# A change to a kernel

A Trainium2 kernel in Tile. Each change is traced through the code before it is run; then its result is given, and at the end why.

## The inputs

From the reference program:

~~~python
D_MODEL = 1024
BATCH = 1
SEQ = 1024
DEPTH = 1
HG_EXPAND = 128
HG_HEADS = D_MODEL // HG_EXPAND
HG_DK = HG_EXPAND
HG_DV = D_MODEL // HG_HEADS
HG_QK = HG_HEADS * HG_DK
HG_WIDTH = HG_HEADS * HG_DV
HG_CHUNK = 64
RET_HEADS = D_MODEL // 256
RET_DK = D_MODEL // RET_HEADS
RET_DV = 2 * RET_DK
RET_QK = RET_HEADS * RET_DK
RET_WIDTH = RET_HEADS * RET_DV
RET_CHUNK = 128
ROPE_BASE = 10000.0
D_FF = 4 * D_MODEL
DEEPNORM_ALPHA = (2 * DEPTH) ** 0.25
DEEPNORM_BETA = (8 * DEPTH) ** -0.25
LN_EPS = 1e-5
HEAD_NORM_EPS = 1e-6
ADA_SCALE = 0.1
IN_SIZES = (HG_QK, HG_QK, HG_WIDTH, HG_WIDTH,
            RET_QK, RET_QK, RET_WIDTH, RET_WIDTH,
            D_MODEL, D_MODEL)
IN_WIDTH = sum(IN_SIZES)
kernel_name = "hgrn2_retention_gated_hybrid_deepnorm_adaln"
_drawn_inputs = setup_inputs
def setup_inputs(seed: int = 0) -> dict:
    key = jax.random.key(seed)
    ks = jax.random.split(key, 20)
    f32 = jnp.float32
    def nrm(k, shape, scale):
        return jax.random.normal(k, shape, f32) * scale
    x = nrm(ks[0], (BATCH, SEQ, D_MODEL), 1.0)
    c = nrm(ks[1], (BATCH, D_MODEL), 1.0)
    positions = jnp.broadcast_to(jnp.arange(SEQ, dtype=jnp.int32), (BATCH, SEQ))
    lb_logits = nrm(ks[2], (DEPTH, HG_QK), 0.5)
    w_ada = nrm(ks[3], (DEPTH, D_MODEL, 6 * D_MODEL), ADA_SCALE * D_MODEL ** -0.5)
    b_ada = nrm(ks[4], (DEPTH, 6 * D_MODEL), 0.01)
    w_in = nrm(ks[5], (DEPTH, D_MODEL, IN_WIDTH), D_MODEL ** -0.5)
    w_pa = nrm(ks[6], (DEPTH, HG_WIDTH, D_MODEL), HG_WIDTH ** -0.5)
    w_pb = nrm(ks[7], (DEPTH, RET_WIDTH, D_MODEL), RET_WIDTH ** -0.5)
    w_o = nrm(ks[8], (DEPTH, D_MODEL, D_MODEL), DEEPNORM_BETA * D_MODEL ** -0.5)
    ln1_g = 1.0 + nrm(ks[9], (DEPTH, D_MODEL), 0.02)
    ln1_b = nrm(ks[10], (DEPTH, D_MODEL), 0.02)
    w_up = nrm(ks[11], (DEPTH, D_MODEL, D_FF), D_MODEL ** -0.5)
    b_up = nrm(ks[12], (DEPTH, D_FF), 0.02)
    w_down = nrm(ks[13], (DEPTH, D_FF, D_MODEL), DEEPNORM_BETA * D_FF ** -0.5)
    b_down = nrm(ks[14], (DEPTH, D_MODEL), 0.02)
    ln2_g = 1.0 + nrm(ks[15], (DEPTH, D_MODEL), 0.02)
    ln2_b = nrm(ks[16], (DEPTH, D_MODEL), 0.02)
    return {"x": x, "c": c, "positions": positions, "lb_logits": lb_logits,
            "w_ada": w_ada, "b_ada": b_ada, "w_in": w_in, "w_pa": w_pa, "w_pb": w_pb,
            "w_o": w_o, "ln1_g": ln1_g, "ln1_b": ln1_b, "w_up": w_up, "b_up": b_up,
            "w_down": w_down, "b_down": b_down, "ln2_g": ln2_g, "ln2_b": ln2_b}
def setup_inputs(seed=0):
    import zlib
    import numpy as np
    out = dict(_drawn_inputs(seed))
    spreads = {}
    factors = {'b_ada': 4.632,
     'ln1_g': 2.721,
     'ln1_b': 2.771,
     'b_up': 4.681,
     'b_down': 18.06,
     'ln2_g': 8.215,
     'ln2_b': 8.181}
    for name, (base, spread) in spreads.items():
        noise = np.random.default_rng([zlib.crc32(name.encode()), seed]).standard_normal(out[name].shape)
        drawn = base * np.exp(spread * noise) if base else spread * noise
        out[name] = __import__('jax').numpy.asarray(drawn.astype(out[name].dtype))
    for name, factor in factors.items():
        out[name] = (out[name] * factor).astype(out[name].dtype)
    return out
~~~

## The kernel

This version passes the check below. Parts that the changes do not touch are left out, as marked.

~~~python
import math
from contextlib import ExitStack
from itertools import chain, islice
import numpy as np
import concourse.bass as bass
import concourse.tile as tile
from concourse import mybir
F32 = mybir.dt.float32
F32R = mybir.dt.float32r
I32 = mybir.dt.int32
U8 = mybir.dt.uint8
AF = mybir.ActivationFunctionType
ALU = mybir.AluOpType
PSUM = bass.MemoryType.PSUM
DRAM = bass.MemoryType.DRAM
P = 128
T = 1024
D = 1024
KT = D // P
HH = 8
RH = 4
DFF = 4 * D
FT = DFF // P
ALPHA = 2.0 ** 0.25
LN_EPS = 1e-5
HEAD_EPS = 1e-6
C_HQ, C_HF, C_HI, C_HG = 0, 1024, 2048, 3072
C_RQ, C_RK, C_RV, C_RG = 4096, 5120, 6144, 8192
C_GA, C_GB = 10240, 11264
B_ADA, B_C, B_G1, B_B1, B_UP, B_LB = 0, 48, 56, 64, 72, 104
N_ROWS = 112
S_SHIFT1, S_SCALE1, S_GATE1, S_SHIFT2, S_SCALE2, S_GATE2 = range(6)
K_ID, K_CAUSAL, K_THETA, K_VSC, K_OSC = 0, 128, 256, 257, 289
N_CONST = 321
DOWN_TAIL = 8
N_LARGE = 14
H_SIZES = (2, 8, 32)
N_MASK = P + 64 + 3 * 384
ADA_WITH = (1, 2)
ADA_AT = (3, 5, 7, 9, 20, 22, 24, 26, 40, 43, 58, 61)
ROT_AT = (13, 17, 21)
# ... lines 42 to 48 stand in the diff
H_STEPS = 9
def constants():
    c = np.zeros((P, N_CONST), np.float32)
    c[:, K_ID:K_ID + P] = np.eye(P, dtype=np.float32)
    j = np.arange(P)[:, None]
    i = np.arange(P)[None, :]
    c[:, K_CAUSAL:K_CAUSAL + P] = (i >= j).astype(np.float32)
    lin = np.arange(P, dtype=np.float32) * np.float32(1.0 / (P - 1))
    lin[-1] = 1.0
    c[:, K_THETA] = (10000.0 ** (-lin.astype(np.float64))).astype(np.float32)
    lg = np.log1p(-np.exp2(np.float32(-5.0) - np.arange(RH, dtype=np.float32))).astype(np.float32)
    for h in range(RH):
        for n in range(T // P):
            t = n * P + np.arange(P)
            c[:, K_VSC + h * 8 + n] = np.exp(float(lg[h]) * (512 - t)) / 16.0
            c[:, K_OSC + h * 8 + n] = np.exp(float(lg[h]) * (t - 512))
    m = np.zeros((P, N_MASK), np.uint8)
    m[:, :P] = np.eye(P, dtype=np.float32)
    r = np.arange(64)[None, :]
    m[:, P:P + 64] = (j % 2 == 0) & (j // 2 == r)
    for n, s in enumerate(H_SIZES):
        half, quad = j // s % 4, j // (4 * s) == r // (2 * s)
        for i, f in enumerate((r // s % 2 * 2, 1, 0)):
            o = P + 64 + 384 * n + 128 * i
            m[:, o:o + 64] = m[:, o + 64:o + 128] = (half == f) & quad
    return c, m
def weave(a, b, na, nb):
    da = db = False
    ia = ib = 0
    while not (da and db):
        if not da and (db or ia * nb <= ib * na):
            ia += 1
            da = next(a, a) is a
        elif not db:
            ib += 1
            db = next(b, b) is b
def mix(*parts):
    order = sorted((a + (b - a) * (i + 0.5) / n, j) for j, (g, n, a, b) in enumerate(parts) for i in range(n))
    for _, j in order:
        next(parts[j][0], None)
def drain(g):
    for _ in g:
        pass
LINE = 256
class Pool:
    def __init__(self, pool):
        self.pool = pool
    def tile(self, shape, dtype=F32, **kw):
        n, size = math.prod(shape[1:]), 1 if dtype == U8 else 4
        full = -(-n * size // LINE) * LINE // size
        if full == n:
            return self.pool.tile(list(shape), dtype, **kw)
        t = self.pool.tile([shape[0], full], dtype, **kw)[:, :n]
        return t if len(shape) == 2 else t.rearrange("p (a b) -> p a b", a=shape[1])
class Trunk:
# ... lines 104 to 126 left out
    def e2(self, dt=F32):
        return self.xp.tile([P, 512], dt, tag="e", bufs=N_SMALL, name=self.uid("e"))
    def e4(self, dt=F32):
        return self.xp.tile([P, T], dt, tag="fk", bufs=4, name=self.uid("fk"))
# ... lines 131 to 139 left out
    def mm3(self, out, wh, wl, uh, ul, start, stop, more=False):
        mm = self.nc.tensor.matmul
        r = mm(out, wh, uh, start=start, stop=False, skip_group_check=more)
        mm(out, wh, ul, start=False, stop=False, skip_group_check=more)
        return r, mm(out, wl, uh, start=False, stop=stop, skip_group_check=more)
# ... lines 145 to 191 left out
    def specs_R(self, groups, extra):
        V = self.nc.vector
        flat = lambda a: a.rearrange("p (a b) -> p a b", a=4)
        lo, up = slice(0, 512), slice(512, 1024)
# ... lines 196 to 266 left out
    def _split_to(self, n):
        while self.w_split < min(n, len(self.w_tiles)):
# ... lines 269 to 287 left out
            elif place == "R":
                hi, lo = (self.wr.tile([P, 1024], F32R, tag="raw", bufs=4, name=self.uid("wr")) for _ in (0, 1))
            else:
                hi = self.wp.tile([P, 1024], F32R, tag="wh", bufs=3, name=self.uid("wh"))
                lo = self.wp.tile([P, 1024], F32R, tag="wl", bufs=3, name=self.uid("wl"))
# ... lines 293 to 296 left out
    def W(self, key, k=8, ahead=2):
        assert self.w_tiles[self.w_next][1] == key, (self.w_tiles[self.w_next][1], key)
        place = self.w_tiles[self.w_next][2]
        self._split_to(self.w_next + 1 + ahead)
        r = self.w_done.pop(self.w_next)
        self.w_next += 1
        if place in ("raw", "s"):
            return r
        hi, lo = r
        v = (lambda x: x.rearrange("p (k c) -> p k c", k=k))
        return v(hi), v(lo)
    def dense_T(self, wh, wl, half, rhs=None, tag="d"):
        rhs = rhs or self.ublk
        pd = self.ps(tag)
        for k in range(KT):
            uh, ul = rhs(k, half)
            self.mm3(pd, wh[:, k], wl[:, k], uh, ul, k == 0, k == KT - 1)
        return pd
# ... lines 315 to 320 left out
    def combos(self, Bf, tp):
# ... lines 322 to 328 left out
        yield from self.combine("T1", t1)
# ... lines 330 to 336 left out
        yield from self.combine("T2", t2)
        yield from self.combine("T3", t3)
        yield from self.combine("T4", t4)
    def product(self, pd, key, name, cb, first):
        wh, wl = self.W(key + (name,), ahead=4)
        uh, ul = self.cb[cb]
        for k in range(4):
            self.mm3(pd, wh[:, k], wl[:, k], uh[:, k], ul[:, k], first and k == 0, k == 3, more=not first)
    def et(self):
        return self.ev.tile([P, 512], F32, tag="e", bufs=self.e_bufs, name=self.uid("e"))
    def keep(self, src):
        t = self.et()
        self.nc.scalar.activation(t, src, AF.Copy)
        return t
    def seven(self, groups):
# ... lines 352 to 354 left out
        for g, (key, use) in enumerate(groups):
            def put(m, half, bank, kept):
                t = self.et()
                V.tensor_tensor(t, bank, kept, op=ALU.add)
# ... lines 359 to 380 left out
    def seven_rows(self, groups):
        V = self.nc.vector
        def product(banks, key, name, cb, first):
            uh, ul = self.cb[cb]
            for k in range(4):
                while self.w_tiles[self.w_next][1][0] == "ada":
                    self.ada_sum(*self.w_tiles[self.w_next][1][1:])
                wh, wl = (a.rearrange("p a b -> p (a b)") for a in self.W(key + (name, k), ahead=4))
                for tt in range(4):
                    ts = slice(tt * P, tt * P + P)
                    self.mm3(banks[tt], uh[:, k, ts], ul[:, k, ts], wh, wl, first and k == 0, k == 3, more=not first)
        def put(m, half, banks, kept):
            for tt in range(4):
                V.tensor_tensor(kept[tt], kept[tt], banks[tt], op=ALU.add)
                use(m, half, tt, kept[tt], False)
# ... lines 396 to 425 left out
    def use_rows(self, dst, silu):
        def use(m, half, tt, src, bank):
            n = 4 * half + tt
            t = src
            if silu:
                t = self.et()
                self.nc.scalar.activation(t, src, AF.Sigmoid)
                self.nc.vector.tensor_tensor(t, t, src, op=ALU.mult)
            elif bank:
# ... lines 435 to 437 left out
    def consts(self):
# ... lines 439 to 460 left out
        sg = self.small[:, 24:32]
        nc.scalar.activation(sg, c, AF.Sigmoid)
        self.cond = self.small[:, 32:40]
        nc.vector.tensor_tensor(self.cond, c, sg, op=ALU.mult)
# ... lines 465 to 478 left out
    def forget_bound(self):
# ... lines 480 to 484 left out
        self.lb = self.small[:, 56:64]
        nc.vector.tensor_tensor(self.lb, e, e, op=ALU.subtract)
        self.omlb = self.small[:, 64:72]
        nc.vector.tensor_scalar(self.omlb, self.lb, -1.0, 1.0, op0=ALU.mult, op1=ALU.add)
# ... lines 489 to 500 left out
    def start(self):
# ... lines 502 to 512 left out
        for gi, (k0, nk) in enumerate(groups):
# ... lines 514 to 524 left out
            elif gi == 4:
# ... lines 526 to 543 left out
        def turn(k, hf):
# ... lines 545 to 550 left out
            nc.scalar.activation(u, pt, AF.Identity,
                                 scale=self.mod[:, S_SCALE1 * 8 + k:S_SCALE1 * 8 + k + 1],
                                 bias=self.mod[:, S_SHIFT1 * 8 + k:S_SHIFT1 * 8 + k + 1])
            uh, ul = self.ublk(k, hf)
            self.split(uh, ul, u)
        combos = self.combos(Bf, self.wp)
        ada(0)
        turn(0, 0)
        turn(0, 1)
        wt = [self.W(("gb", 0, 0), ahead=0), self.W(("gb", 0, 1), ahead=0), self.W(("gb", 1, 0), ahead=0)]
        banks = [[self.ps("d"), self.ps("d")], [self.ps("d"), self.ps("a")], [self.ps("a"), self.ps("b")]]
        ada(1)
        done = 1
        for k in range(KT):
            if done + 1 < len(groups) and where[k][1] == 0 and where[k][0] + 2 > done:
                done += 1
                ada(done)
            for hf in (0, 1):
                if k + 1 < KT:
                    turn(k + 1, hf)
                if k == KT - 1:
                    break
                for (wh, wl), bk in zip(wt, banks):
                    self.mm3(bk[hf], wh[:, k], wl[:, k], *self.ublk(k, hf), k == 0, False)
            if k >= 4 and k < 7:
                next(combos)
        for j, ((wh, wl), bk) in enumerate(zip(wt, banks)):
            for hf in (0, 1):
                self.mm3(bk[hf], wh[:, k], wl[:, k], *self.ublk(k, hf), False, True)
            if j == 0:
                self._split_to(self.w_next + 1)
        self.forget_bound()
        self.tc.keep_in_program_order(nc.sync.dma_start(self.b12_d, Bf["B12"].rearrange("p k t -> p (k t)")))
        return banks, combos
    def start_end(self, banks, combos):
        nc = self.nc
        nc.gpsimd.dma_start(self.mask8, self.i["k_mask"])
        for m in range(4):
            if m == 3:
                wh, wl = self.W(("gb", 1, 1))
                banks.append([])
            for hf in (0, 1):
                if m == 3:
                    banks[3].append(self.dense_T(wh, wl, hf))
                sg = self.wp.tile([P, 512], F32, tag="gate", bufs=2, name=self.uid("gate"))
                nc.scalar.activation(sg, banks[m][hf], AF.Sigmoid)
                nc.gpsimd.dma_start(self.gb_d[m][:, hf * 512:hf * 512 + 512], sg)
        drain(combos)
    def use_gate(self, dst, silu):
        def use(m, half, src, bank):
            nc = self.nc
            t = self.et()
            nc.scalar.activation(t, src, AF.Sigmoid)
            if silu:
# ... lines 605 to 627 stand in the diff
            nc.gpsimd.dma_start(self.f_d[h][:, sl], f)
            nc.gpsimd.dma_start(self.k_d[h][:, sl], t)
        return use
    def use_turned(self, dst):
        kept = {}
        def use(m, half, src, bank):
            if m == 0:
                kept[half] = src
                return
            V = self.nc.vector
            sl = slice(half * 512, half * 512 + 512)
            pe, po = kept[half], src
            cos, sin = self.cos[:, sl], self.sin[:, sl]
            t = [self.et() for _ in range(3)]
            V.tensor_tensor(t[0], pe, cos, op=ALU.mult)
            V.tensor_tensor(t[1], pe, sin, op=ALU.mult)
            V.tensor_tensor(t[2], po, sin, op=ALU.mult)
            V.tensor_tensor(t[0], t[0], t[2], op=ALU.subtract)
            V.tensor_tensor(pe, po, cos, op=ALU.mult)
            V.tensor_tensor(t[1], t[1], pe, op=ALU.add)
            for e in (0, 1):
                self.nc.gpsimd.dma_start(dst[e * P:(e + 1) * P, sl], t[e])
        return use
    def reload(self):
        t = self.ut(F32)
# ... lines 653 to 662 stand in the diff
                yield from self.h_dense(p)
    def h_load(self, p, hd):
        nc = self.nc
        h = 2 * p + hd
        s = self.hst.setdefault(p, [dict(), dict()])[hd]
        s["q"], s["f"], s["k"] = self.hq[hd], self.e4(), self.e4()
# ... lines 669 to 698 stand in the diff
            s["v"] = v
        c0 = p % 2 * 256
        self.nc.sync.dma_start(v, self.hi_d[p // 2][:, c0:c0 + 256].rearrange("(t p) c -> p t c", p=P))
    def h_levels(self, p, hd):
        nc = self.nc
        h = 2 * p + hd
        s = self.hst[p][hd]
        q, f, k = s["q"], s["f"], s["k"]
        S = [self.hS[(2 * h + hf) % len(self.hS)] for hf in (0, 1)]
        V = nc.vector
        fv = f.rearrange("p (b two) -> p two b", two=2)
        V.tensor_tensor(q[:, 2], q[:, 1], fv[:, 1], op=ALU.mult)
        yield
        for bk in range(4):
            pa = self.ps("a", (P, 384)).rearrange("p (c b w) -> p c b w", c=2, w=3)
            for c in (0, 1):
                n = 2 * bk + c
                nc.tensor.matmul(pa[:, c].rearrange("p b w -> p w b"), k[:, n * P:(n + 1) * P], q[:, :, n * 64:(n + 1) * 64], start=True, stop=True)
            Sv = S[bk // 2][:, bk % 2 * 2:bk % 2 * 2 + 2, :].rearrange("p c (b two) -> p c b two", two=2)
            mk = self.mask8[:, :P].rearrange("p (b two) -> p b two", two=2).unsqueeze(1).to_broadcast([P, 2, 64, 2])
            V.copy_predicated(Sv, mk, pa[:, :, :, 0:2])
            V.copy_predicated(Sv[:, :, :, 1], self.mask8[:, P:P + 64].unsqueeze(1).to_broadcast([P, 2, 64]), pa[:, :, :, 2])
            if bk == 1:
                yield
        X = self.hX
        qp = X[:, 0]
        V.tensor_tensor(qp.rearrange("p (b two) -> p two b", two=2), q[:, 0::2],
                        fv[:, 0].unsqueeze(1).to_broadcast([P, 2, T // 2]), op=ALU.mult)
        ke = k.rearrange("p (b two) -> p two b", two=2)[:, 0]
        V.tensor_tensor(ke, ke, fv[:, 1], op=ALU.mult)
        Dt = self.hD[hd]
        V.tensor_tensor(Dt, fv[:, 0], fv[:, 1], op=ALU.mult)
        for ln, sz in enumerate(H_SIZES):
            B = T // (4 * sz)
            Xv = X.rearrange("p w (b f s) -> p w f b s", f=4, s=sz)
            kv = k.rearrange("p (b f s) -> p f b s", f=4, s=sz)
            Dv = Dt.rearrange("p (b f) -> p f b", f=4)
            D2 = self.xp.tile([P, 2 * B], F32, tag=f"D{2 * ln + 1}", bufs=1, name=self.uid("D"))
            last = sz == H_SIZES[-1]
            D4 = self.xp.tile([P, B], F32, tag=f"D{2 * ln + 2}", bufs=2 if last else 1, name=self.uid("D"))
            by = lambda d, *sh: (d if len(sh) == 2 else d.unsqueeze(1).to_broadcast([P, 2, B])).unsqueeze(len(sh)).to_broadcast([P, *sh])
            V.tensor_tensor(Xv[:, 1, 2], Xv[:, 0, 3], by(Dv[:, 2], B, sz), op=ALU.mult)
            V.tensor_tensor(Xv[:, 1, 1::2], Xv[:, :, 2], by(Dv[:, 1], 2, B, sz), op=ALU.mult)
            D2v = D2.rearrange("p (b two) -> p two b", two=2)
            V.tensor_tensor(D2v, Dv[:, 0::2], Dv[:, 1::2], op=ALU.mult)
            V.tensor_tensor(D4, D2v[:, 0], D2v[:, 1], op=ALU.mult)
            yield
            for bk in range(4):
                pa = self.ps("a", (P, 384))
                for c in (0, 1):
                    n = 2 * bk + c
                    mv = X[:, :, n * P:(n + 1) * P].rearrange("p w (b r) -> p b w r", r=4 * sz)[:, :, :, sz:]
                    nc.tensor.matmul(pa[:, c * 192:(c + 1) * 192].rearrange("p (b w r) -> p b w r", w=2, r=3 * sz),
                                     k[:, n * P:(n + 1) * P], mv, start=True, stop=True)
                pv = pa.rearrange("p (b w r s) -> p b w r s", w=2, r=3, s=sz)
                Sv = S[bk // 2][:, bk % 2 * 2:bk % 2 * 2 + 2, :].rearrange("p c (b f s) -> p (c b) f s", f=4, s=sz)
                if sz == 32 and p == 3:
                    qv = pv.rearrange("p b w r s -> p b (w r) s")
                    for r0, dst, src in ((0, slice(1, 2), slice(0, 1)), (64, slice(3, 4), slice(2, 3)), (32, slice(2, 4), slice(1, 5, 3)),
                                         (0, slice(2, 4), slice(3, 6, 2))):
# ... lines 759 to 762 left out
                for j, (dst, src) in enumerate(((Sv[:, :, 1::2], pv[:, :, 0, 0::2]), (Sv[:, :, 2:4], pv[:, :, :, 1]),
                                                (Sv[:, :, 2:4], pv[:, :, 1, 0::2]))):
                    o = P + 64 + 384 * ln + 128 * j
                    V.copy_predicated(dst, self.mask8[:, o:o + 128].rearrange("p (b two s) -> p b two s", two=2, s=sz), src)
# ... lines 767 to 770 left out
            if last:
                Q = s["Q"] = [self.e2() for _ in (0, 1)]
                for hf in (0, 1):
                    bs = slice(hf * B // 2, hf * B // 2 + B // 2)
# ... lines 775 to 784 left out
    def h_states(self, p, hd):
        nc = self.nc
        h = 2 * p + hd
        s = self.hst[p][hd]
        k, v, Q, S, Dt = s["k"], s["v"], s["Q"], s["S"], s["D"]
        def turned(hf):
            g = self.e2()
            nc.sync.dma_start(g, self.hg_d[h][:, hf * 512:hf * 512 + 512])
            pb = self.ps("b")
            for c in range(4):
                cs = slice(hf * 512 + c * P, hf * 512 + c * P + P)
                nc.tensor.transpose(pb[:, c * P:(c + 1) * P], k[:, cs], self.ident)
            kt = self.e2()
# ... lines 798 to 801 left out
        yield
        for hf in (0, 1):
            g, kt = nxt
            ob, sq = (self.e2().rearrange("p (c e) -> p c e", c=4) for _ in (0, 1))
            ms = self.xp.tile([P, 4], F32, tag="ms", bufs=2, name=self.uid("ms"))
            for c in range(4):
                n = 4 * hf + c
                vn = v[:, n, hd * P:(hd + 1) * P]
                po = self.ps("c", (P, P))
                if n > 0:
                    nc.tensor.matmul(po, Q[hf][:, c * P:(c + 1) * P], state, start=True, stop=False)
                nc.tensor.matmul(po, S[hf][:, c, :], vn, start=n == 0, stop=True)
                nc.scalar.activation(ob[:, c, :], po, AF.Copy)
                nc.scalar.activation(sq[:, c, :], ob[:, c, :], AF.Square, accum_out=ms[:, c:c + 1])
                if n < 7:
                    pu = self.ps("c", (P, P))
                    nc.tensor.matmul(pu, kt[:, c * P:(c + 1) * P], vn, start=True, stop=True)
                    ns = self.xp.tile([P, P], F32, tag="st", bufs=2, name=self.uid("st"))
                    if n == 0:
                        nc.vector.tensor_copy(ns, pu)
                    else:
                        nc.vector.scalar_tensor_tensor(ns, state, Dt[:, n:n + 1], pu, op0=ALU.mult, op1=ALU.add)
                    state = ns
                if n == 2:
                    nxt = turned(1)
                if c == 3:
                    nc.vector.tensor_scalar(ms, ms, 1.0 / P, HEAD_EPS, op0=ALU.mult, op1=ALU.add)
                    rs = self.xp.tile([P, 4], F32, tag="rs", bufs=2, name=self.uid("rs"))
                    nc.gpsimd.tensor_tensor(rs, ms, self.mhalf[:, :4], op=ALU.pow)
                    self.later(H_DEFER[h // 7][0], lambda ob=ob, rs=rs, hf=hf, g=g: self.h_scale(h, hf, ob, rs, g))
                yield
    def h_scale(self, h, hf, ob, rs, g):
        for c in range(4):
            r = self.nc.scalar.activation(ob[:, c, :], ob[:, c, :], AF.Copy, scale=rs[:, c:c + 1])
            if c == 0:
                self.tc.keep_in_program_order(r)
        self.later(H_DEFER[h // 7][1], lambda: self.h_out(h, hf, ob, g))
    def h_out(self, h, hf, ob, g):
        nc = self.nc
        pb = self.ps("b")
        for c in range(4):
            r = nc.tensor.transpose(pb[:, c * P:(c + 1) * P], ob[:, c, :], self.ident)
            if c == 0:
                self.tc.keep_in_program_order(r)
        ot = self.e2()
        nc.vector.tensor_tensor(ot, pb, g, op=ALU.mult)
        nc.gpsimd.dma_start(self.oh_d[h][:, hf * 512:hf * 512 + 512], ot)
    def h_stream(self):
        states = iter(())
        for h in range(HH + 1):
            p, hd = divmod(h, 2)
            levels = self.h_levels(p, hd) if h < HH else iter(())
            if hd == 1 and p < 3:
                self.h_values(p + 1)
# ... lines 856 to 862 stand in the diff
            assert next(levels, None) is None
            if h < HH:
                states = self.h_states(p, hd)
        while self.pend:
            self.tick()
            yield
    def gate_proj(self, what, dst, ms):
        nc = self.nc
        for m in ms:
            wh, wl = self.W((what, m // 2, m % 2))
            for hf in (0, 1):
                pd = self.dense_T(wh, wl, hf)
                sg = self.e2()
                nc.scalar.activation(sg, pd, AF.Sigmoid)
                nc.gpsimd.dma_start(dst[m][:, hf * 512:hf * 512 + 512], sg)
                yield
    def h_merge(self):
        nc = self.nc
        o = []
        for e in range(KT):
            t = self.wr.tile([P, 1024], F32, tag="raw", bufs=4, name=self.uid("ohr"))
            nc.sync.dma_start(t, self.oh_d[e])
            o.append(self.ut(k=2))
            self.split(o[e][:, 0], o[e][:, 1], t)
        yield
        rhs = lambda k, half: (o[k][:, 0, half * 512:half * 512 + 512], o[k][:, 1, half * 512:half * 512 + 512])
        for m in range(KT):
            wh, wl = self.W(("pa", m // 2, m % 2))
            for hf in (0, 1):
                sl = slice(hf * 512, hf * 512 + 512)
                sg = self.e2()
                nc.sync.dma_start(sg, self.ga_d[m][:, sl])
                pd = self.dense_T(wh, wl, hf, rhs)
                nc.vector.tensor_tensor(sg, pd, sg, op=ALU.mult)
                nc.gpsimd.dma_start(self.y1_d[m][:, sl], sg)
                yield
    def rotary(self):
        nc = self.nc
        V = nc.vector
        MAG = 12582912.0
        TWO_PI = 2.0 * math.pi
        def parts(v, bits):
            out = []
            for b in bits:
                if b is None:
                    out.append(float(np.float32(v)))
                    break
                q = 2.0 ** (math.floor(math.log2(abs(v))) + 1 - b)
                h = math.floor(v / q) * q
                out.append(h)
                v -= h
            return out
        p2 = parts(TWO_PI, (9, 9, 11, None))
        c16 = math.remainder(65536.0, TWO_PI)
        q16 = parts(abs(c16), (8, 8, None))
        sgn = 1.0 if c16 > 0 else -1.0
        W = 256
# ... lines 920 to 924 left out
        for s in range(T // W):
            cs = slice(s * W, (s + 1) * W)
            pi = self.rp.tile([P, W], I32, tag="rot_i", bufs=1, name=self.uid("rot"))
            nc.sync.dma_start(pi, self.i["positions"][0:1, cs].to_broadcast([P, W]))
            a, m, y, n = (self.rp.tile([P, W], F32, tag="rot_" + c, bufs=1, name=self.uid("rot")) for c in "amyn")
# ... lines 930 to 943 left out
            nc.scalar.activation(y, a, AF.Sin, scale=0.5)
# ... lines 945 to 947 left out
    def r_qk(self, h):
# ... lines 949 to 952 left out
        for hf in (0, 1):
            sl = slice(hf * 512, hf * 512 + 512)
            q, k = ([self.e2() for _ in (0, 1)] for _ in (0, 1))
            for t, d in ((q, self.rq_d), (k, self.rk_d)):
                for e in (0, 1):
                    nc.sync.dma_start(t[e], d[h][e * P:(e + 1) * P, sl])
# ... lines 959 to 975 left out
    def r_scores(self, h, q, k):
# ... lines 977 to 979 left out
        for c in range(4):
            cs = slice(c * P, (c + 1) * P)
# ... lines 982 to 986 left out
        sf = self.e2().rearrange("p (c i) -> p c i", c=4)
        nc.vector.tensor_tensor(sf, pa.rearrange("p (c i) -> p c i", c=4),
                                self.cst[:, K_CAUSAL:K_CAUSAL + P].unsqueeze(1).to_broadcast([P, 4, P]), op=ALU.mult)
        sh, sl = (self.e2(F32R).rearrange("p (c i) -> p c i", c=4) for _ in (0, 1))
        self.split(sh, sl, sf)
        self.rst[h].setdefault("s", []).append((sh, sl))
# ... lines 993 to 995 left out
    def r_v(self, h, n):
        nc = self.nc
        hi, lo = self.e2(F32R), self.e2(F32R)
# ... lines 999 to 1001 left out
        nc.scalar.activation(hi, t, AF.Copy, scale=sc)
        nc.vector.scalar_tensor_tensor(lo, t, sc, hi.bitcast(F32), op0=ALU.mult, op1=ALU.subtract)
        return hi, lo
    def r_head(self, h, banks="ccb"):
# ... lines 1006 to 1015 left out
        for n in range(8):
            g = self.e2()
# ... lines 1018 to 1022 left out
            cs = slice(c * P, (c + 1) * P)
            ns = None
            if n < 7:
                kh, kl = st["kn"][n // 2]
                ns = []
                for e in (0, 1):
                    es = slice(e * P, (e + 1) * P)
                    for i, (l, r) in enumerate(((kh, vh), (kl, vh), (kh, vl))):
                        mm(G[e], l[:, n % 2, es], r, start=n == 0 and i == 0, stop=i == 2, skip_group_check=n > 0)
                    gg = self.e4(F32R)
# ... lines 1033 to 1036 left out
            sh, sl = st["s"][hf]
            pairs = [(sh[:, c, :], vh), (sl[:, c, :], vh), (sh[:, c, :], vl)]
# ... lines 1039 to 1046 left out
            nc.scalar.activation(of[n], po, AF.Copy, scale=self.cst[:, K_OSC + h * 8 + n:K_OSC + h * 8 + n + 1])
# ... lines 1048 to 1050 left out
    def r_heads(self):
        for h in range(2, RH):
            yield from self.r_head(h)
# ... lines 1054 to 1056 left out
    def r_fill(self):
        yield from self.h_merge()
        self.os = [self.r_merge_in(1, e) for e in range(4)]
    def r_norm(self, h, n, of, g):
# ... lines 1061 to 1068 left out
        nc.scalar.activation(of, of, AF.Copy, scale=rs)
        self.later(3, lambda: self.r_out(h, n, of))
    def r_out(self, h, n, of):
# ... lines 1072 to 1075 left out
        ot = self.e2().rearrange("p (e t) -> p e t", e=4)
        nc.scalar.activation(ot, pb.rearrange("p (e t) -> p e t", e=4), AF.Copy)
        nc.gpsimd.dma_start(self.or_d[h].rearrange("(e p) t -> p e t", p=P)[:, :, n * P:(n + 1) * P], ot)
    def ada_sum(self, sec, g):
        raws = self.W(("ada", sec, g), ahead=4)
        acc = self.e2()[:, :256] if self.ap is None else self.ap.tile([P, 256], F32, tag="adacc", bufs=4, name=self.uid("acc"))
# ... lines 1082 to 1084 left out
    def ada_sums(self):
        pr = None
        for n, (acc, sec, g) in enumerate(self.acc):
            if n % 2 == 0:
                pr = self.ps("a")
            pn = pr[:, n % 2 * 256:n % 2 * 256 + 256]
# ... lines 1091 to 1095 left out
    def ada_row(self, acc, sec, g, pr):
        nc = self.nc
        nc.tensor.matmul(pr, self.ones, acc, start=True, stop=True)
        br = (self.et() if self.ap else self.e2())[:1, :256]
        nc.sync.dma_start(br, self.i["b_ada"][0:1, sec * D + 256 * g:sec * D + 256 * g + 256])
        nc.vector.scalar_tensor_tensor(br, pr, 1.0, br, op0=ALU.add, op1=ALU.add)
# ... lines 1102 to 1108 left out
    def r_merge_acc(self, h, mp, os, halves, key, ahead):
        nc, V = self.nc, self.nc.vector
        wh, wl = self.W(key, k=4, ahead=ahead)
        for j in (0, 1):
            m = 2 * mp + j
            ms = slice(j * P, (j + 1) * P)
            for hf in halves:
                sl = slice(hf * 512, hf * 512 + 512)
                if h == RH - 1:
                    gb = self.e2()
                    nc.sync.dma_start(gb, self.gb_d[m][:, sl])
                    y1 = self.e2()
                    nc.sync.dma_start(y1, self.y1_d[m][:, sl])
                pd = self.ps("d")
                for e in range(4):
                    self.mm3(pd, wh[:, e, ms], wl[:, e, ms], os[e][0][:, sl], os[e][1][:, sl], e == 0, e == 3)
                if h == 0:
                    t = self.e2()
                    nc.scalar.activation(t, pd, AF.Copy)
# ... lines 1128 to 1131 left out
                V.tensor_tensor(ya, ya, pd, op=ALU.add)
# ... lines 1133 to 1135 left out
    def r_first(self):
        os = [self.r_merge_in(0, e) for e in range(4)]
        for mp in range(4):
            yield from self.r_merge_acc(0, mp, os, (0, 1), ("pb", 0, mp, 0), 2)
# ... lines 1140 to 1150 left out
    def out_proj(self):
# ... lines 1152 to 1161 left out
        def coefs():
            AB = op.tile([P, 16], F32, name="u2AB")
            A, B = AB[:, 0:8], AB[:, 8:16]
# ... lines 1165 to 1170 left out
            for j in range(2):
                js = slice(j * 512, j * 512 + 512)
# ... lines 1173 to 1179 left out
        def y_parts(t):
            yh = self.wp.tile([P, 8, P], F32R, tag="wh", bufs=3, name=self.uid("yh"))
            yl = self.wp.tile([P, 8, P], F32R, tag="wl", bufs=3, name=self.uid("yl"))
            for q in (0, 1):
                ks = slice(4 * q, 4 * q + 4)
# ... lines 1185 to 1187 left out
        for t in range(8):
# ... lines 1189 to 1194 left out
            for ch in (0, 1):
                cs = slice(ch * 512, ch * 512 + 512)
# ... lines 1197 to 1205 left out
            nc.scalar.activation(z, z, AF.Identity, scale=rs, bias=nm)
# ... lines 1207 to 1216 left out
    def out_second(self, t, z, A, B, RA, RB):
        nc, V = self.nc, self.nc.vector
        hf, tl = t // 4, t % 4
        ts = slice(tl * P, (tl + 1) * P)
# ... lines 1221 to 1223 left out
        for q in (0, 1):
# ... lines 1225 to 1227 left out
            for k in range(4):
                kk = 4 * q + k
                nc.scalar.activation(self.u2f[f"B{q + 1}{hf + 1}"][:, k, ts], pt[:, k * P:(k + 1) * P], AF.Identity,
                                     scale=A[:, kk:kk + 1], bias=B[:, kk:kk + 1])
# ... lines 1232 to 1237 left out
        elif t > 3:
            next(self.u2, None)
    def second_parts(self, hf):
        for q in (0, 1):
            b = f"B{q + 1}{hf + 1}"
            yield from self.combine(b, self.u2f[b])
    def keep_h(self, j, name, t):
        self.nc.gpsimd.dma_start(self.h_d[j][name], t)
    def use_square(self, j, tile, last):
        V = self.nc.vector
        h = {}
        def use(m, half, src, bank):
# ... lines 1250 to 1252 left out
            nc.scalar.activation(t, src, AF.Relu, bias=self.cols[:, B_UP + i:B_UP + i + 1])
# ... lines 1254 to 1262 left out
            elif name == "L22":
# ... lines 1264 to 1276 left out
    def up_plain(self):
        wt = [self.W(("up", 0, t)) for t in (0, 1)]
        use = self.use_square(0, self.rt, (1, 1))
        for half in (0, 1):
            for m in (0, 1):
                use(m, half, self.dense_T(*wt[m], half), True)
    def down_seven(self):
# ... lines 1284 to 1300 left out
        def prepare(n):
# ... lines 1302 to 1305 left out
            if p == 0 and s < 4:
                raws[j] = self.W(("dn", s, j))
# ... lines 1308 to 1311 left out
            elif right == "R11":
                src = r[0][:, 0]
            elif right == "T1":
                src = self.t1 = tmp()
                V.tensor_tensor(src, r[0][:, 512:], r[0][:, :512], op=ALU.subtract)
            elif right == "T2":
                src = T2[j]
                V.tensor_tensor(src, r[1], self.t1, op=ALU.subtract)
            elif right == "R22":
                src = r[0][:, 512:]
                V.tensor_tensor(T2[j], r[0][:, :512], T2[j], op=ALU.subtract)
            elif right == "T3":
# ... lines 1324 to 1331 left out
        def multiply(n, tts, last):
# ... lines 1333 to 1335 left out
            for tt in tts:
                ts = slice(tt * P, tt * P + P)
# ... lines 1338 to 1341 left out
        lo, up = slice(0, 512), slice(512, 1024)
# ... lines 1343 to 1350 left out
        def second_part(t):
            mv, rs = self.norm_stats(stats[:, t])
            for cs in (lo, up):
                z = rows[t][:, cs]
                V.scalar_tensor_tensor(z, z, mv[:, 0:1], consts["lg"][:, cs], op0=ALU.subtract, op1=ALU.mult)
                V.scalar_tensor_tensor(z, z, rs, consts["lb"][:, cs], op0=ALU.mult, op1=ALU.add)
# ... lines 1357 to 1367 left out
        for n, (s, j, p) in enumerate(seq):
            if n + AHEAD < len(seq):
                prepare(n + AHEAD)
            if n == 4:
                for name, ap in (("g2", self.g_d[S_GATE2]), ("lg", i["ln2_g"]), ("lb", i["ln2_b"])):
# ... lines 1373 to 1382 left out
                continue
            multiply(n, range(4), j == J - 1)
            if j < J - 1:
                continue
            for tt in range(4):
                X, Y = banks["X"][tt], banks["Y"][tt]
                if (s, p) == (0, 0):
                    keep(Y, tt, lo)
                elif (s, p) == (0, 1):
                    add(X, tt, lo)
                    later.append(lambda tt=tt: first_part(tt, lo))
                elif (s, p) == (1, 0):
                    keep(Y, 4 + tt, up)
                elif (s, p) == (1, 1):
                    keep(X, tt, up)
                elif s == 2:
                    add(X, 4 + tt, up)
                    later.append(lambda tt=tt: first_part(4 + tt, up))
                elif s == 3:
                    add(Y, tt, up)
                    later.append(lambda tt=tt: first_part(tt, up))
            if s == 3:
                later += [lambda tt=tt: second_part(tt) for tt in range(4)]
def build(ctx, tc, ins, out):
    k = Trunk(ctx, tc, ins, out)
    k.pool("edge", "right").pool.tile([P, 24], F32, name="edge")
    k.up = k.pool("u", "left")
    k.cp = k.pool("const", "left")
    k.wr = k.pool("raw", "left")
    k.psum = k.pool("psum", space=PSUM)
    k.dp = k.pool("dram", space=DRAM)
    dt = lambda name, n, rows=P: [k.dp.tile([rows, T], F32, name=f"{name}{j}") for j in range(n)]
    k.oh_d, k.hg_d = dt("oh_d", HH), dt("hg_d", HH)
    k.v_d, k.rg_d = ([k.dp.tile([T, 512], F32, name=f"{c}_d{h}") for h in range(RH)] for c in ("v", "rg"))
    k.hi_d = [k.dp.tile([T, 512], F32, name=f"hi_d{h}") for h in (0, 1)]
    k.or_d = dt("or_d", RH, 512)
    k.q_d, k.f_d, k.k_d = dt("q_d", HH), dt("f_d", HH), dt("k_d", HH)
    k.rq_d, k.rk_d = dt("rq_d", RH, 256), dt("rk_d", RH, 256)
    k.ga_d, k.gb_d, k.y1_d = dt("ga_d", KT), dt("gb_d", KT), dt("y1_d", KT)
    k.h_d = [{c: k.dp.tile([P, 512], F32, name=f"h_d{j}{c}") for c in ("L11", "L12", "L22", "S1", "S2", "S3", "S4")}
             for j in range(FT // 2)]
    k.yb_d = [[k.dp.tile([P, 2048], F32, name=f"yb_d{a}{b}") for b in (0, 1)] for a in (0, 1)]
    k.b12_d = k.dp.tile([P, 2048], F32, name="b12_d")
    k.z2_d = [k.dp.tile([P, D], F32, name=f"z2_d{t}") for t in range(8)]
    k.g_d = {s: k.dp.tile([1, D], F32, name=f"g_d{s}") for s in (S_GATE1, S_GATE2)}
    w_in = ins["w_in"]
    light = []
    for j in range(4):
        light.append((("hg", j), C_HG + 256 * j, k.use_gate(lambda m, j=j: k.hg_d[2 * j + m], True)))
        light.append((("ga", j), C_GA + 256 * j, k.use_gate(lambda m, j=j: k.ga_d[2 * j + m], False)))
    kept = light[:3]
    del light[:3]
    for h in range(RH):
        kept.append((("rq", h), C_RQ + 256 * h, k.use_turned(k.rq_d[h])))
        if h < RH - 1:
# ... lines 1438 to 1444 stand in the diff
    for p in (p for p in range(4) if p not in H_SEVEN):
        plain.append(k.in_turn(*(k.spec_T(w_in, 0, c0 + 256 * p, (c, p)) for c, c0 in (("hq", C_HQ), ("hf", C_HF)))))
    ada = []
    for s, g in ADA_ORDER:
        c0 = s * D + 256 * g
        pcs = [ins["w_ada"][512 * i:512 * i + 512, c0:c0 + 256].rearrange("(k p) c -> p k c", p=P) for i in (0, 1)]
        ada.append((pcs, [(("ada", s, g), "raw", None)]))
    for h in range(RH):
        if h == 1:
            for m in range(4):
                plain.append(k.spec_T(ins["w_pa"], 0, 256 * m, ("pa", m)))
        for hv in (0, 1) if h == RH - 1 else (0,):
            for mp in range(4):
                w = ins["w_pb"][512 * h:512 * h + 512, 256 * mp:256 * mp + 256].rearrange("(k p) c -> p k c", p=P)
                plain.append(k.spec_1(w, ("pb", h, mp, hv)))
                if h in ADA_WITH and mp % 2 == 1:
                    plain.append(ada.pop())
                if h == RH - 1:
                    kk = 4 * hv + mp
                    plain.append(k.spec_1(ins["w_o"][kk * P:(kk + 1) * P, :], ("wo", kk), "R" if kk == 6 else "w" if kk == 7 else "U"))
    plain.append(k.spec_T(ins["w_up"], 0, 0, ("up", 0)))
    ups = [(("up", j), k.use_square(j, k.rt, (1, 0))) for j in range(1, 16)]
    rest = k.specs_S([(ins["w_up"], 256 * key[1], key, False) for key, _ in ups])
    wd = ins["w_down"]
    two = lambda j, cs: wd[256 * j:256 * j + 256, cs].rearrange("(k p) c -> p k c", p=P)
    lo, up = slice(0, 512), slice(512, 1024)
    for st in range(4):
        for j in range(FT // 2):
            pcs = {0: [two(j, lo)],
                   1: [wd[256 * j:256 * j + P, :], wd[256 * j + P:256 * j + 256, up]],
                   2: [two(j, up)],
                   3: [wd[256 * j + P:256 * j + 256, :]]}[st]
            rest.append((pcs, [(("dn", st, j), "raw", None)]))
    rows = [(("hi", 0), k.use_rows(k.hi_d, False))]
    rows += [(("rv", g), k.use_rows(k.v_d[2 * g:2 * g + 2], False)) for g in (0, 1)]
    rows += [(("rg", g), k.use_rows(k.rg_d[2 * g:2 * g + 2], True)) for g in (0, 1)]
    sevens = k.specs_R([(w_in, {"hi": C_HI, "rv": C_RV, "rg": C_RG}[key[0]] + 1024 * key[1], key) for key, _ in rows],
                       [(ADA_AT[j], spec) for j, spec in enumerate(ada)])
    sevens += k.specs_S([(w_in, c0, key, key[0] in ("rq", "rk")) for key, c0, _ in kept])
    k.build_stream([first, sevens, plain, rest], {("gb", 2, 0): 1})
    with ExitStack() as sb:
        with ExitStack() as sx:
            k.wp = k.pool("w0", "left", sx)
            with ExitStack() as s:
                k.st = k.pool("start", "right", s)
                begun = k.start()
            k.sp = k.pool("s", "right", sb)
            k.w_phase = 1
            k.start_end(*begun)
        with ExitStack() as se:
            k.ev = k.pool("ev", "left", se)
            k.e_bufs = 12
            k.rp = k.pool("rot", "left", se)
            k.cos = k.rp.tile([P, T], F32, name="cos")
# ... lines 1499 to 1505 left out
            weave(k.seven([(key, use) for key, _, use in kept]), turns, 12, 2)
    k.hst, k.rst = {}, {}
# ... lines 1508 to 1510 left out
    with ExitStack() as s:
# ... lines 1512 to 1522 left out
        hq = [k.up.tile([P, 2048], F32, tag="U", bufs=N_LARGE, name=f"hq{j}") for j in (0, 1)]
        k.hq = [t[:, :1536].rearrange("p (w b) -> p w b", w=3) for t in hq]
        k.hD = [t[:, 1536:] for t in hq]
        k.hv = [k.ut(F32, 8) for _ in (0, 1)]
        for hd in (0, 1):
            k.h_load(0, hd)
            if hd == 0:
# ... lines 1530 to 1534 left out
        nf, n = 8 * (4 - len(H_SEVEN)), 9 * H_STEPS
        mix((rec, n - 4, 4, n), (k.h_fill(), nf, 4, H_FILL), (pb, 16, H_FILL, PB_END), (r1, R1_N, R1_AT, n))
# ... lines 1537 to 1544 left out
        for h in range(1, RH):
            os, k.os = k.os, []
            for hv in ((0,), (1,)) if h == RH - 1 else ((0, 1),):
                for mp in range(4):
# ... lines 1549 to 1555 left out
                    if h == RH - 1:
                        k.wo.append(k.W(("wo", 4 * hv[0] + mp), k=1, ahead=0 if final else 2))
# ... lines 1558 to 1587 left out
def kernel(**inputs):
    import concourse.bacc as bacc
    from concourse.bass_utils import run_bass_kernel_spmd
# ... lines 1591 to 1610 left out
~~~

## The check

Each version is built for the chip and then run in the instruction-level simulator with its race detector on. The run must end, and the outputs must be finite and agree with the reference within bounds. A version can fail by a data race, a semaphore race, a deadlock, NaN or inf, wrong values, a read of memory that it has not written, or a refusal by the build. The simulator fills memory that was never written with NaN and refuses most reads of bytes that still belong to an earlier tile. Tile gives a tile its slot at its first write; tiles of one tag take their slots in the order in which the code first writes them, while other ready work may be reordered; a deadlock over slots is found when the kernel is built.

## Change 1, to the kernel above

~~~diff
--- before.py
+++ after.py
@@ -42,7 +42,7 @@
 N_SMALL = 15
 H_SEVEN = (0,)
 GB_N, H_LOAD = 5, 5
-H_FILL = 63
+H_FILL = 56
 PB_END, R1_N, R1_AT = 85, 3, 72
 ADA_ORDER = [(s, g) for s in (S_GATE2, S_GATE1, S_SCALE2, S_SHIFT2) for g in range(4)]
 H_DEFER = ((1, 2), (2, 3))
@@ -605,23 +605,23 @@
                 nc.vector.tensor_tensor(t, t, src, op=ALU.mult)
             nc.gpsimd.dma_start(dst(m)[:, half * 512:half * 512 + 512], t)
         return use
-    def use_query(self, p):
+    def use_query(self, p, tile):
         def use(m, half, src, bank):
             nc = self.nc
             h = 2 * p + m
-            sg, t = self.et(), self.et()
+            sg, t = tile(), tile()
             nc.scalar.activation(sg, src, AF.Sigmoid)
             pr, sr = (a.rearrange("p (b two) -> p two b", two=2) for a in (src, sg))
             tv = t.rearrange("p (two b) -> p two b", two=2)
             nc.vector.scalar_tensor_tensor(tv, pr, self.omlb[:, h:h + 1], sr, op0=ALU.mult, op1=ALU.mult)
             nc.gpsimd.dma_start(self.q_d[h].rearrange("p (w b) -> p w b", w=2)[:, :, half * 256:half * 256 + 256], tv)
         return use
-    def use_forget(self, p):
+    def use_forget(self, p, tile):
         def use(m, half, src, bank):
             nc = self.nc
             h = 2 * p + m
             sl = slice(half * 512, half * 512 + 512)
-            f, t = self.et(), self.et()
+            f, t = tile(), tile()
             nc.scalar.activation(f, src, AF.Sigmoid)
             nc.scalar.activation(t, src, AF.Sigmoid, scale=-1.0)
             nc.scalar.activation(f, f, AF.Identity, scale=self.omlb[:, h:h + 1], bias=self.lb[:, h:h + 1])
@@ -653,10 +653,13 @@
         self.nc.sync.dma_start(t.rearrange("p k t -> p (k t)"), self.b12_d)
         yield from self.combine("B12", t)
     def h_dense(self, p):
-        self.hst.setdefault(p, [dict(), dict()])
+        uses = {"hq": self.use_query(p, self.e2), "hf": self.use_forget(p, self.e2)}
         for hd in (0, 1):
             for what in ("hq", "hf"):
-                yield from self.h_cols(p, what, hd)
+                wh, wl = self.W((what, p, hd))
+                for hf in (0, 1):
+                    uses[what](hd, hf, self.dense_T(wh, wl, hf), True)
+                    yield
     def h_fill(self):
         for p in range(4):
             if p not in H_SEVEN:
@@ -669,30 +672,6 @@
         nc.sync.dma_start(s["q"][:, 0:2], self.q_d[h].rearrange("p (w b) -> p w b", w=2))
         nc.sync.dma_start(s["f"], self.f_d[h])
         nc.sync.dma_start(s["k"], self.k_d[h])
-    def h_cols(self, p, what, hd):
-        nc = self.nc
-        h = 2 * p + hd
-        s = self.hst[p][hd]
-        wh, wl = self.W((what, p, hd))
-        if what == "hq":
-            s["q"] = self.hq[hd]
-        elif what == "hf":
-            s["f"], s["k"] = self.e4(), self.e4()
-        for hf in (0, 1):
-            sl = slice(hf * 512, hf * 512 + 512)
-            pd = self.dense_T(wh, wl, hf)
-            if what == "hf":
-                nc.scalar.activation(s["f"][:, sl], pd, AF.Sigmoid)
-                nc.scalar.activation(s["k"][:, sl], pd, AF.Sigmoid, scale=-1.0)
-                nc.scalar.activation(s["f"][:, sl], s["f"][:, sl], AF.Identity,
-                                     scale=self.omlb[:, h:h + 1], bias=self.lb[:, h:h + 1])
-            else:
-                sg = self.e2()
-                nc.scalar.activation(sg, pd, AF.Sigmoid)
-                pr, sr = (a.rearrange("p (b two) -> p two b", two=2) for a in (pd, sg))
-                nc.vector.scalar_tensor_tensor(s["q"][:, 0:2, hf * 256:hf * 256 + 256], pr, self.omlb[:, h:h + 1], sr,
-                                               op0=ALU.mult, op1=ALU.mult)
-            yield
     def h_values(self, p):
         v = self.hv[p % 2]
         for s in self.hst.setdefault(p, [dict(), dict()]):
@@ -856,7 +835,7 @@
             for n in range(H_STEPS):
                 next(states, None)
                 next(levels, None)
-                if n == H_LOAD and h > 0 and (h + 1) // 2 in H_SEVEN:
+                if n == H_LOAD and 0 < h < HH - 1:
                     self.h_load((h + 1) // 2, (h + 1) % 2)
                 self.tick()
                 yield
@@ -1438,7 +1417,7 @@
             kept.append(light.pop(0))
         kept.append((("rk", h), C_RK + 256 * h, k.use_turned(k.rk_d[h])))
     for p in H_SEVEN:
-        kept += [(("hq", p), C_HQ + 256 * p, k.use_query(p)), (("hf", p), C_HF + 256 * p, k.use_forget(p))]
+        kept += [(("hq", p), C_HQ + 256 * p, k.use_query(p, k.et)), (("hf", p), C_HF + 256 * p, k.use_forget(p, k.et))]
     kept += light
     first = [k.spec_T(w_in, 0, C_GB + 256 * m, ("gb", m)) for m in (0, 1)]
     plain = [k.spec_T(w_in, 0, C_GB + 256 * m, ("gb", m), ("U" if m == 2 else "w", "w")) for m in (2, 3)]
~~~

### Trace

**Step 1, the diff in order.**
- `H_FILL` goes from 63 to 56. In `mix` the fill now spans positions 4 to 56 and `pb` spans 56 to `PB_END` = 85.
- `use_query` and `use_forget` take a tile function, so their scratch comes from `ev` or from `xp` tag "e" (15 slots).
- `h_dense` runs `self.W`, `dense_T` (PSUM tag "d") and a use per half. Results go to DRAM `q_d`, `f_d`, `k_d` for heads 2 to 7.
- `h_cols` goes away; with it go the direct writes to `self.hq[hd]` and to the two `e4` tiles.
- `h_stream` calls `h_load` at step 5 of iterations 1 to 6: `hq[hd][:, 0:2]` and two "fk" tiles are filled by sync DMA.
- The `kept` line passes `k.et`.

**Step 2, names and generator counts.** `use_query(p, k.et)` matches the new signature, and `h_dense` passes `self.e2`, whose default dtype is F32. `h_dense` yields 2 x 2 x 2 = 8 times for each p, and p is 1, 2, 3: 24 items. `nf = 8 * (4 - len(H_SEVEN))` is also 24.

The weights are asked for in the order (hq,p,0), (hf,p,0), (hq,p,1), (hf,p,1), as `h_cols` asked. The key assertion in `W` sees no new order within the fill.

**Step 3, is each head in DRAM before its load is issued?** This is the decisive question, because a load placed earlier in the code than the stores would read unwritten DRAM. Recurrence step s sits in `mix` at position s + 0.5, since `(rec, n - 4, 4, n)` has 77 items over 77 positions and starts at step 4. Fill item i sits at 4 + 52(i + 0.5)/24. The use runs before its `yield`, so item i includes its stores.

- Head 2: items 0 to 3, the last at 11.58. The load is at h=1, n=5: step 14, position 14.5.
- Head 3: last item 7 at 20.25; load at 23.5.
- Head 4: last item 11 at 28.92; load at 32.5.
- Head 5: last item 15 at 37.58; load at 41.5.
- Head 6: last item 19 at 46.25; load at 50.5.
- Head 7: last item 23 at 54.92; load at h=6, step 59, position 59.5.

With 63 the last item would lie at 61.77, after 59.5; the new constant is what puts it in front. The code before `mix` that takes the first four recurrence steps is left out, but the `n - 4` and the start of 4 describe it. The smallest margin, 2.92 positions at head 2, is whole fill items wide.

**Step 4, which heads are loaded?** `0 < h < HH - 1` gives h = 1 to 6, so heads 2 to 7. Heads 0 and 1 come from `for hd in (0, 1): k.h_load(0, hd)` in `build`. No head is missed or loaded twice. The old condition, `(h + 1) // 2 in H_SEVEN` with h > 0, never held. `h_levels` of head h+1 first runs at n=0 of iteration h+1, after its load.

**Step 5, the dictionary.** `h_dense` no longer creates `self.hst[p]`. `h_values(p + 1)` runs at iterations 1, 3 and 5 before the loop over n, with `setdefault`, and `h_load` uses `setdefault` as well. Keys "q", "f", "k" are set by `h_load`, "v" by `h_values`. Every name has a writer.

**Step 6, the layout through DRAM.** `use_query` writes a [P, 2, 256] view to `q_d[h]` seen as (w=2, b=512), at columns `half * 256` onwards. `h_load` reads the same (w b) view into `q[:, 0:2]`, which is [P, 2, 512]. The removed code wrote `s["q"][:, 0:2, hf * 256:...]`, the same places. For f and k the slice is `half * 512`, and the load takes all 1024 columns. Scale and bias use h = 2p + m, with m passed as hd. Values agree.

**Step 7, "fk" slots.** Could the load in iteration h ask for a slot that is released only by later code? Four slots hold f and k of heads h-1 and h. The last printed read of head h-1's k is in `turned(1)`, called when n == 2 inside `h_states`. The first `yield` there comes after the first pair, so c = 2 falls in stream step 3. At stream step 5 those transposes are already issued; f of h-1 was read in `h_levels`, one iteration earlier. Both slots come free without waiting on anything later. `r_head` also takes "fk" tiles, but the r1 part starts at 73.5, unchanged against the recurrence and well after the last load at 59.5.

**Step 8, overwriting `hq`.** The load of head h+1 writes the `hq` tile of head h-1. Its readers are that head's levels, complete before iteration h, since `h_levels` has nine yields for the `H_STEPS` = 9 steps. The states read Q and `Dt`; if `Dt` is the tile's columns from 1536, the load (columns 0 to 1023) does not touch it. The DMA's wait on the earlier readers is Tile's.

**Step 9, "e" slots.** Each fill item now takes two tiles where hq took one. Its printed accesses lie inside the item. Around it the states hold Q (2), g and kt for two halves (4), ob and sq (2), and perhaps a deferred ob and g (2): 10. With the next Q pair even counted at the same moment it is 12, and 14 with the fill's two, under 15. Some lines are left out, so this count is an estimate; the transient pair has no later reader that could hold it.

**Step 10, operands.** `scalar_tensor_tensor` has one PSUM tensor input, `pr`; `sr` is in SBUF. The Trainium skill's PSUM page allows VectorE one PSUM tensor input, so that is legal. The DMAs read SBUF, never PSUM.

**Step 11, the moved `pb`.** Its first item shifts from 63.69 to 56.91, still after the last fill item, so fill and `pb` weights keep their order. Ten `pb` items instead of eight now precede r1. The definitions of `pb` and `r1` are left out; 16 items fit `r_first`, and the printed parts of `r_head` call no `W`.

**Step 12, weighing.** No fault was met. The riskiest new access is the load of head 7 from DRAM, closed by `H_FILL = 56`, which places its last store at 54.92 ahead of 59.5. The remaining doubt is slot pressure in lines left out. The forecast is that the version should pass.

Verdict before the run: it passes the check (chance of passing: 86 in 100).

### Result

The version passed the check.

## Why change 1 passed

A near version produced NaN or inf:

~~~text
NonfiniteError: f_d5_116 has 65536 nan elements, 50%
~~~

From that version to this one:

~~~diff
--- before.py
+++ after.py
@@ -43,5 +43,5 @@
 H_SEVEN = (0,)
 GB_N, H_LOAD = 5, 5
-H_FILL = 63
+H_FILL = 56
 PB_END, R1_N, R1_AT = 85, 3, 72
 ADA_ORDER = [(s, g) for s in (S_GATE2, S_GATE1, S_SCALE2, S_SHIFT2) for g in range(4)]
~~~

The change sends heads 2 to 7 through DRAM, so every half stored by `h_dense` must stand in program order before `h_load` reads it. In `mix`, the load of head h+1 is at 9h + 5.5, and fill item i is at 4 + (`H_FILL` - 4)(i + 0.5)/24. With `H_FILL = 56` the last items of heads 2 to 7 lie at 11.58, 20.25, 28.92, 37.58, 46.25 and 54.92, ahead of loads at 14.5, 23.5, 32.5, 41.5, 50.5 and 59.5.

The near version differs only in 63. There heads 2 to 4 end at 12.60, 22.44 and 32.27, still in time. Head 5's two `hf` items fall at 39.65 and 42.10, around its load at 41.5: one half of `f_d[5]` is stored, the other not yet written when the load reads it. That is 65536 of 131072 elements, the 50% that the message reports for `f_d5`. The code's order and the check's NaN fill decide the case; Tile can only order a load after a store already traced.

The kernel before the change passed with 63 because `h_cols` wrote `s["f"]` and `s["k"]` directly in SBUF and its `h_load` in `h_stream` never ran.

On a chip. No chip run of this version is shown, and a pass in the simulator leaves that open.

The trace in hindsight. The forecast was right, and step 3 decided it. Its six store and load positions recount correctly. Its remark on 63 cites the last head, 61.77 after 59.5; that is true, but head 5 fails earlier, at 42.10 against 41.5. One phrase is false: the margin "is whole fill items wide"; 2.92 positions over a spacing of 2.17 make 1.35 items.

Step 8's "`Dt` is the tile's columns from 1536" does not hold for the states: `h_states` takes `s["D"]`, which left-out lines set to the last `D4`, a tile of its own. Step 9's slot count was an estimate and step 11 leaned on the unprinted `pb` and `r1`. The pass settles that slots and weight order hold at the build.

To carry over. When a producer woven with its consumer is rerouted through DRAM, compute the trace position of each block's last store and of its load from the interleaving constants, for every block and not only the last.
